# A change to a kernel

A Trainium2 kernel in Tile. Each change is traced through the code before it is run; then its result is given, and at the end why.

## The inputs

From the reference program:

~~~python
D_MODEL = 1024
BATCH = 1
SEQ = 256
DEPTH = 2
N_A_LAYERS = DEPTH // 2
N_B_LAYERS = DEPTH - N_A_LAYERS
CONV_WIDTH = 3
FFN_HIDDEN = -(-8 * D_MODEL // (3 * 256)) * 256
N_HEADS = 16
N_KV_GROUPS = 4
HEADS_PER_GROUP = N_HEADS // N_KV_GROUPS
HEAD_DIM = 64
L_CMP = 32
D_CMP = 16
L_SLC = 64
N_SEL = 16
WINDOW = 512
CMP_HIDDEN = 256
Q_BLOCK = 64
N_KV_SETS = 6
RMS_EPS = 1e-5
NEG_INF = -1e30
FORCE_BONUS = 1e4
DEPTH_2 = 1
ATTN_WIDTH = D_MODEL // 2
ATTN_HEAD_DIM = 64
N_ATTN_HEADS = ATTN_WIDTH // ATTN_HEAD_DIM
MLSTM_WIDTH = D_MODEL - ATTN_WIDTH
N_MLSTM_HEADS = 4
MLSTM_HEAD_DIM = MLSTM_WIDTH // N_MLSTM_HEADS
MLSTM_CHUNK = 64
CONV_WIDTH_2 = 4
DILATED_PATTERNS = ((128, 1), (512, 4), (2048, 16))
ATTN_BLOCK = 128
ATTN_SCALE = ATTN_HEAD_DIM ** -0.5
D_FF = ((8 * D_MODEL // 3 + 255) // 256) * 256
N_MOD = 6
RMS_EPS_2 = 1e-6
IN_COLS = sum(IN_SPLITS)
_drawn_inputs = setup_inputs
def setup_inputs(seed=0):
    out = dict(first_inputs(seed))
    for name, value in second_inputs(seed + 1).items():
        if name != "x":
            out[name + "_2"] = value
    return out
def setup_inputs(seed=0):
    import zlib
    import numpy as np
    out = dict(_drawn_inputs(seed))
    spreads = {}
    factors = {'kv_norm': 7.14,
     'cmp_pe_k': 8.0,
     'cmp_pe_v': 8.0,
     'b_norm': 8.0,
     'f_norm': 2.959,
     'g_mix_2': 4.337,
     'b_conv_2': 64.0,
     'b_igate_2': 200.0,
     'q_norm_g_2': 8.0,
     'k_norm_g_2': 8.0,
     'mlstm_norm_g_2': 19.65,
     'g_ffn_2': 4.078}
    for name, (base, spread) in spreads.items():
        noise = np.random.default_rng([zlib.crc32(name.encode()), seed]).standard_normal(out[name].shape)
        drawn = base * np.exp(spread * noise) if base else spread * noise
        out[name] = __import__('jax').numpy.asarray(drawn.astype(out[name].dtype))
    for name, factor in factors.items():
        out[name] = (out[name] * factor).astype(out[name].dtype)
    return out
~~~

## The kernel

This version passes the check below.

~~~python
import math
from contextlib import ExitStack
import numpy as np
import concourse.bass as bass
import concourse.tile as tile
from concourse import mybir
from concourse._compat import with_exitstack
F32 = mybir.dt.float32
F32R = mybir.dt.float32r
AF = mybir.ActivationFunctionType
OP = mybir.AluOpType
AX = mybir.AxisListType
T, D, F = 256, 1024, 2816
NJ = F // 256
NEG = -1.0e30
SLOPES = [2.0 ** (-8.0 * (h + 1) / 16.0) for h in range(16)]
CFG = dict(raw=4, hl=10, xt=4, s4=6, s2=13, s1=10, mm=2, acc=4, tp=2, cmph=1, q01=2, q21=6, lag1=2, lag2=3,
           ada0=5, adas=1, mch=(6, 3, 4, 7, 5), ach=(0, 1, 2), mlag=(0, 1, 2), alag=(0, 1, 2), dnx=3, mpos=0,
           ptd=0, wch=(4, 5, 6, 7, 0, 1, 2, 3), pab=(6, 3), kvp=1, qp=1, cmpo=(0, 1))
def _pieces():
    p = [("a_in", c, h) for c in (2, 4, 3, 5, 0, 1) for h in range(2)]
    p += [("a_out", c, h) for c in range(2) for h in range(2)]
    for j in range(NJ):
        p += [("gu0", j, h) for h in range(2)] + [("dn0", j, 0)]
    p += [("kv", c, h) for c in range(3) for h in range(2)]
    p += [("w1k", 0, h) for h in range(2)] + [("w1v", 0, h) for h in range(2)]
    p += [("qg", c, h) for c in range(3) for h in range(2)]
    p += [("wo", c, h) for c in range(2) for h in range(2)]
    for j in range(NJ):
        p += [("gu1", j, h) for h in range(2)] + [("dn1", j, 0)]
    p += [("ada", c, h) for c in range(12) for h in range(2)]
    p += [("w_in", c, h) for c in range(8) for h in range(2)]
    p += [("w_out", c, h) for c in range(2) for h in range(2)]
    for j in range(NJ):
        p += [("gu2", j, h) for h in range(2)] + [("dn2", j, 0)]
    return {k: i for i, k in enumerate(p)}
PIECES = _pieces()
WIDTH = {("qg", 1): 304, ("qg", 2): 256, ("w_in", 6): 264, ("w_in", 7): 256}
Q_ORDER = [4 * (2 * (c // 4) + s) + c % 4 for c in range(8) for s in range(2)]
_COLS = [("a_norm", 8), ("f_norm0", 8), ("kv_norm", 8), ("b_norm", 8), ("f_norm1", 8), ("g_mix", 8),
         ("g_ffn", 8), ("a_conv", 24), ("w_conv", 32), ("b_conv", 8), ("mlstm_g", 4), ("q_g", 1),
         ("k_g", 1), ("cT", 8), ("pe_k", 16), ("pe_v", 16), ("b_if", 8)]
COL = {}
_o = 0
for _n, _w in _COLS:
    COL[_n] = slice(_o, _o + _w)
    _o += _w
NCOL = _o
_TABS = [("ident", 128), ("ones", 128), ("R", 256), ("lnc", 256), ("mask", 256), ("triu", 256),
         ("Rc", 32), ("slope", 16), ("qscale", 8)]
TAB = {}
_o = 0
for _n, _w in _TABS:
    TAB[_n] = slice(_o, _o + _w)
    _o += _w
NTAB = _o
def _tables():
    t = np.zeros((128, NTAB), np.float32)
    q = np.arange(128)[:, None]
    k = np.arange(256)[None, :]
    t[:, TAB["ident"]] = np.eye(128)
    t[:, TAB["ones"]] = 1.0
    dist = q + 128 - k
    t[:, TAB["R"]] = np.where(dist >= 0, -dist, NEG)
    c = ((dist >= 0) & (dist <= 128)) * 1.0 + ((dist >= 0) & (dist % 4 == 0)) + ((dist >= 0) & (dist % 16 == 0))
    t[:, TAB["lnc"]] = np.where(c > 0, np.log(np.maximum(c, 1.0)), NEG)
    t[:, TAB["mask"]] = np.where(k >= q, 0.0, NEG)
    t[:, TAB["triu"]] = (k >= q) * 1.0
    rc = np.full((128, 2, 16), NEG)
    n = np.arange(15)[None, :]
    for b in range(2):
        tt = q + 128 * b
        rc[:, b, :15] = np.where(16 * n + 31 <= tt, 16 * n + 15.5 - tt, NEG)
    t[:, TAB["Rc"]] = rc.reshape(128, 32)
    t[:, TAB["slope"]] = np.array([SLOPES[h] for h in Q_ORDER])[None, :]
    for cc in range(8):
        for s in range(2):
            t[s * 64:(s + 1) * 64, TAB["qscale"].start + cc] = 0.125 / SLOPES[Q_ORDER[2 * cc + s]]
    return t
class Net:
    def __init__(self, ctx, tc, wall, cols, tabs, w2, rows, x, out, stop=99, cfg=None):
        self.tc, self.nc = tc, tc.nc
        self.wall, self.rows, self.xin, self.out, self.stop = wall, rows, x, out, stop
        cfg = dict(CFG, **(cfg or {}))
        nc = self.nc
        e = ctx.enter_context
        self.cn = e(tc.tile_pool(name="cn", bufs=1))
        self.wp = e(tc.tile_pool(name="wp", bufs=1))
        self.ac = e(tc.tile_pool(name="ac", bufs=1))
        self.ps = e(tc.tile_pool(name="ps", bufs=1, space=bass.MemoryType.PSUM))
        self.cfg = cfg
        self.cache, self.rawc = {}, {}
        self.x = [self.cn.tile([128, D], F32, name=f"x{b}") for b in range(2)]
        self.ident = self.cn.tile([128, 128], F32, name="ident")
        nc.scalar.dma_start(self.ident, tabs[:, :128])
        self.cols = self.cn.tile([128, NCOL], F32, name="cols")
        nc.scalar.dma_start(self.cols, cols)
        for b in range(2):
            for h in range(2):
                nc.sync.dma_start(self.x[b][:, h * 512:(h + 1) * 512],
                                  x[b * 128:(b + 1) * 128, h * 512:(h + 1) * 512])
            if b == 0:
                self.raw(("a_in", 2, 0), 0)
                self.raw(("a_in", 2, 0), 1)
        self.tabs = self.cn.tile([128, NTAB - 128], F32, name="tabs")
        self.tabs_in = tabs
        self.w2_in = w2
        self.mhalf = self.cn.tile([128, 8], F32, name="mhalf")
        nc.gpsimd.memset(self.mhalf, -0.5)
    def tab(self, n):
        s = TAB[n]
        return self.tabs[:, s.start - 128:s.stop - 128]
    def col(self, n, i=None, m=1):
        s = COL[n]
        return self.cols[:, s] if i is None else self.cols[:, s.start + i:s.start + i + m]
    def s4(self, name, shape=None, dt=F32):
        return self.ac.tile([128, 1056] if shape is None else shape, dt, name=name, tag="s4", bufs=self.cfg["s4"])
    def s2(self, name, shape=None, dt=F32):
        return self.ac.tile([128, 512] if shape is None else shape, dt, name=name, tag="s2", bufs=self.cfg["s2"])
    def s1(self, name, shape=None, dt=F32):
        return self.ac.tile([128, 256] if shape is None else shape, dt, name=name, tag="s1", bufs=self.cfg["s1"])
    def sm(self, name, w, bufs=4):
        return self.ac.tile([128, w], F32, name=name, tag=f"sm_{name}", bufs=bufs)
    def xt(self, name):
        return self.ac.tile([128, 8, 128], F32R, name=name, tag="xt", bufs=self.cfg["xt"])
    def pm(self, shape=None):
        return self.ps.tile(shape or [128, 512], F32, name="pm", tag="pm", bufs=self.cfg["mm"])
    def pa(self, shape=None):
        return self.ps.tile(shape or [128, 512], F32, name="pa", tag="pa", bufs=self.cfg["acc"])
    def pt(self, shape=None):
        return self.ps.tile(shape or [128, 4, 128], F32, name="pt", tag="pt", bufs=self.cfg["tp"])
    def raw(self, key, sub):
        k = key + (sub,)
        if k not in self.rawc:
            n = 2 * WIDTH.get(key[:2], 512)
            t = self.wp.tile([128, n], F32, name="raw", tag="raw", bufs=self.cfg["raw"])
            self.nc.sync.dma_start(t, self.wall[PIECES[key]][:, sub * n:(sub + 1) * n])
            self.rawc[k] = t
        return self.rawc[k]
    def split(self, hi, lo, src):
        return self.nc.scalar.copy(hi, src), self.nc.vector.tensor_sub(lo, src, hi.bitcast(F32))
    def w(self, key, sub):
        k = key + (sub,)
        if k not in self.cache:
            n = 2 * WIDTH.get(key[:2], 512)
            r = self.raw(key, sub)
            if key[0] in ("dn0", "dn1") and 2 * NJ - 4 <= 2 * key[1] + sub < 2 * NJ - 4 + self.cfg["dnx"]:
                hi, lo = self.s4("hi4", [128, n], F32R), self.s4("lo4", [128, n], F32R)
            else:
                hi = self.wp.tile([128, n], F32R, name="hi", tag="hi", bufs=self.cfg["hl"])
                lo = self.wp.tile([128, n], F32R, name="lo", tag="lo", bufs=self.cfg["hl"])
            gain = {"kv": "kv_norm", "qg": "b_norm"}.get(key[0])
            if gain is None:
                self.split(hi, lo, r)
            else:
                for i in range(2):
                    s = slice(i * n // 2, (i + 1) * n // 2)
                    g = self.col(gain, 4 * key[2] + 2 * sub + i)
                    self.nc.scalar.activation(hi[:, s], r[:, s], AF.Copy, scale=g)
                    self.nc.vector.scalar_tensor_tensor(lo[:, s], r[:, s], g, hi[:, s].bitcast(F32), op0=OP.mult,
                                                        op1=OP.subtract)
            self.cache[k] = (hi, lo)
        return self.cache[k]
    def mm3(self, ps, xh, xl, wh, wl, start, stop):
        mm = self.nc.tensor.matmul
        mm(ps, xh, wh, start=start, stop=False)
        mm(ps, xh, wl, start=False, stop=False)
        mm(ps, xl, wh, start=False, stop=stop)
    def proj(self, ps, x, wname, c, kts=range(8), ends=(0, 7)):
        xh, xl = x
        n = WIDTH.get((wname, c), 512)
        for kt in kts:
            hi, lo = self.w((wname, c, kt // 4), (kt % 4) // 2)
            o = (kt % 2) * n
            self.mm3(ps, xh[:, kt, :], xl[:, kt, :], hi[:, o:o + n], lo[:, o:o + n], kt == ends[0], kt == ends[1])
    def pipeline(self, items, stages, lags, hooks={}):
        for i in range(len(items) + lags[-1]):
            if i in hooks:
                hooks[i]()
            for f, lag in zip(stages, lags):
                if 0 <= i - lag < len(items):
                    f(*items[i - lag])
    def rstd_of(self, parts, eps):
        nc = self.nc
        t = self.sm("ms", 1)
        nc.vector.tensor_scalar(t, parts[:, 0:1], parts[:, 1:2], eps, op0=OP.add, op1=OP.add)
        r = self.sm("rstd", 1, bufs=8)
        nc.gpsimd.tensor_tensor(r, t, self.mhalf[:, 0:1], op=OP.pow)
        return r
    def squares(self, b, parts, h):
        j = self.s2("sqj")
        self.nc.scalar.activation(j, self.x[b][:, h * 512:(h + 1) * 512], AF.Square, scale=1.0 / 32.0,
                                  accum_out=parts[:, h:h + 1])
    def transposed(self, src4, evac):
        p = self.pt()
        for i, s in enumerate(src4):
            self.nc.tensor.transpose(p[:, i, :], s, self.ident)
        return evac(p)
    def xT_half(self, b, h, dst, gain=None, src=None, affine=None):
        nc = self.nc
        src = self.x[b] if src is None else src
        p = self.pt()
        for i in range(4):
            k = h * 4 + i
            o = (i if src is not self.x[b] else k) * 128
            nc.tensor.transpose(p[:, i, :], src[:, o:o + 128], self.ident)
        hl = [d[:, h * 4:h * 4 + 4, :] for d in dst]
        if gain is None and affine is None:
            return self.split(*hl, p)
        t = self.s2("xg", [128, 4, 128])
        if affine is None:
            nc.vector.tensor_mul(t, p, gain[:, h * 4:h * 4 + 4].unsqueeze(2).to_broadcast([128, 4, 128]))
        else:
            for i in range(4):
                k = h * 4 + i
                if i % 2:
                    nc.scalar.activation(t[:, i, :], p[:, i, :], AF.Identity, scale=affine[0][:, k:k + 1],
                                         bias=affine[1][:, k:k + 1])
                else:
                    nc.vector.tensor_scalar(t[:, i, :], p[:, i, :], affine[0][:, k:k + 1], affine[1][:, k:k + 1],
                                            op0=OP.mult, op1=OP.add)
        return self.split(*hl, t)
    def norm(self, gain, eps, post=None):
        X, R, parts = {}, {}, {}
        def after(b, h, bank):
            if h == 0:
                X[b] = self.xt("xh"), self.xt("xl")
                parts[b] = self.sm("parts", 2)
            xs = self.x[b][:, h * 512:(h + 1) * 512]
            if bank is not None:
                self.nc.vector.tensor_add(xs, xs, bank)
            self.xT_half(b, h, X[b], gain)
            self.squares(b, parts[b], h)
            if h == 1:
                r = self.rstd_of(parts[b], eps)
                R[b] = post(r) if post else r
        return after, X, R
    def norm_mod(self, aff, eps, gate=None, fin=None):
        nc = self.nc
        X, parts, later = {}, {}, []
        def after(b, h, bank):
            if h == 0:
                parts[b] = self.sm("parts4", 4)
            hs = slice(h * 512, (h + 1) * 512)
            xs = self.x[b][:, hs]
            if gate is None:
                nc.vector.tensor_add(xs, xs, bank)
            else:
                t = self.s2("gy")
                nc.vector.tensor_mul(t, bank, gate[:, hs])
                nc.vector.tensor_add(xs, xs, t)
            self.squares(b, parts[b][:, :2], h)
            if fin is not None:
                nc.vector.tensor_mul(xs, xs, fin[h])
                self.squares(b, parts[b][:, 2:], h)
            if h == 0:
                return
            if fin is None:
                rr = self.rstd_of(parts[b], eps)
            else:
                t, u = self.sm("ms", 1), self.sm("ms", 1)
                nc.vector.tensor_scalar(t, parts[b][:, 0:1], parts[b][:, 1:2], eps, op0=OP.add, op1=OP.add)
                nc.vector.scalar_tensor_tensor(u, t, 1.0e-6, parts[b][:, 2:3], op0=OP.mult, op1=OP.add)
                nc.vector.tensor_add(u, u, parts[b][:, 3:4])
                rr, r = self.sm("rstd", 1, bufs=8), self.sm("rstd", 1, bufs=8)
                nc.gpsimd.tensor_tensor(rr, u, self.mhalf[:, 0:1], op=OP.pow)
                nc.gpsimd.tensor_tensor(r, t, self.mhalf[:, 0:1], op=OP.pow)
            X[b] = self.xt("xh"), self.xt("xl")
            for k in range(2):
                ks = slice(k * 512, (k + 1) * 512)
                xn = self.s2("xn")
                nc.vector.tensor_scalar(xn, self.x[b][:, ks], rr, None, op0=OP.mult)
                self.marks = self.xT_half(b, k, X[b], src=xn, affine=aff)
            if fin is not None:
                later.append((b, r))
        def finish():
            for b, r in later:
                nc.vector.tensor_scalar(self.x[b], self.x[b], r, None, op0=OP.mult)
        return after, X, finish
    def ffn(self, layer, x, rs, after, between=None):
        nc = self.nc
        acc = [[self.pa() for _ in range(2)] for _ in range(2)]
        hts = {}
        def gu(b, j):
            p = self.pm()
            self.proj(p, x[b], f"gu{layer}", j)
            sg, h = self.s1("sg"), self.s1("hh")
            if rs is None:
                nc.scalar.activation(sg, p[:, :256], AF.Silu)
                nc.vector.tensor_mul(h, sg, p[:, 256:])
            else:
                nc.scalar.activation(sg, p[:, :256], AF.Silu, scale=rs[b])
                nc.vector.scalar_tensor_tensor(h, sg, rs[b], p[:, 256:], op0=OP.mult, op1=OP.mult)
            q = self.pt([128, 2, 128])
            for i in range(2):
                nc.tensor.transpose(q[:, i, :], h[:, i * 128:(i + 1) * 128], self.ident)
            hh, hl = self.s1("hth", [128, 2, 128], F32R), self.s1("htl", [128, 2, 128], F32R)
            self.split(hh, hl, q)
            hts[b, j] = (hh, hl)
        def dn(b, j):
            hh, hl = hts.pop((b, j))
            last = j == NJ - 1
            for n, i in ((0, 0), (0, 1), (1, 0), (1, 1)) if last else ((0, 0), (1, 0), (0, 1), (1, 1)):
                hi, lo = self.w((f"dn{layer}", j, 0), i)
                self.mm3(acc[b][n], hh[:, i, :], hl[:, i, :], hi[:, n * 512:(n + 1) * 512],
                         lo[:, n * 512:(n + 1) * 512], j == 0 and i == 0, last and i == 1)
                if last and i == 1:
                    after(b, n, acc[b][n])
        for j in range(NJ):
            gu(0, j)
            if j:
                dn(0, j - 1)
            if j == NJ - 1:
                dn(0, j)
            gu(1, j)
            if j:
                dn(1, j - 1)
            if between:
                between(j)
        dn(1, NJ - 1)
    def mixer_a(self, after):
        nc = self.nc
        def post(r):
            r2 = self.sm("r2", 1)
            nc.vector.tensor_mul(r2, r, r)
            return r, r2
        first, X, RS = self.norm(self.col("a_norm"), 1e-5, post)
        for b in range(2):
            for h in range(2):
                first(b, h, None)
        nc.scalar.dma_start(self.tabs, self.tabs_in[:, 128:])
        cvT = [self.s4(f"cvT{h}", [128, 4, 258]) for h in range(2)]
        for h in range(2):
            nc.gpsimd.memset(cvT[h][:, :, 0:2], 0.0)
        csb = {}
        Y = [(self.xt("yh"), self.xt("yl")) for b in range(2)]
        us = {}
        def conv(b, h):
            u = self.s2("u", [128, 4, 128])
            for i in range(4):
                k = h * 4 + i
                s = 128 * b
                nc.vector.tensor_scalar(u[:, i, :], cvT[h][:, i, s:s + 128], self.col("a_conv", k), None, op0=OP.mult)
                for j in (1, 2):
                    nc.vector.scalar_tensor_tensor(u[:, i, :], cvT[h][:, i, s + j:s + j + 128],
                                                   self.col("a_conv", 8 * j + k), u[:, i, :], op0=OP.mult, op1=OP.add)
            us[b, h] = u
        for c in (2, 4, 3, 5, 0, 1):
            for b in range(2):
                p = self.pm() if b else self.pa()
                self.proj(p, X[b], "a_in", c)
                h = c % 2
                if c in (2, 3):
                    t = self.s2("csb")
                    nc.scalar.activation(t, p, AF.Copy, scale=RS[b][1])
                    csb[b] = t
                elif c in (4, 5):
                    cv = self.s2("cv")
                    nc.vector.tensor_mul(cv, p, csb[b])
                    q = self.pt()
                    for i in range(4):
                        nc.tensor.transpose(q[:, i, :], cv[:, i * 128:(i + 1) * 128], self.ident)
                    nc.scalar.copy(cvT[h][:, :, 2 + 128 * b:130 + 128 * b], q)
                    conv(b, h)
                else:
                    t = self.s2("bsb")
                    nc.scalar.activation(t, p, AF.Copy, scale=RS[b][0])
                    q = self.pt()
                    for i in range(4):
                        nc.tensor.transpose(q[:, i, :], t[:, i * 128:(i + 1) * 128], self.ident)
                    y = self.s2("y", [128, 4, 128])
                    nc.vector.tensor_mul(y, q, us[b, h])
                    self.split(Y[b][0][:, h * 4:h * 4 + 4, :], Y[b][1][:, h * 4:h * 4 + 4, :], y)
        self.outproj(Y, "a_out", after)
    def outproj(self, Y, name, after):
        for c in range(2):
            for b in range(2):
                p = self.pa()
                self.proj(p, Y[b], name, c)
                after(b, c, p)
    def nsa(self, X, R, after):
        nc, cf = self.nc, self.cfg
        tp, cp = nc.tensor.transpose, nc.scalar.copy
        XD = [self.s4("xd", [128, 4, 240]) for _ in range(2)]
        KT = self.s4("kT", [128, 2, 2, 256])
        V = [self.s2("v", [128, 2, 256]) for _ in range(2)]
        QT = {}
        w2 = self.s2("w2", [128, 2, 2, 128])
        nc.scalar.dma_start(w2, self.w2_in)
        for c in range(3):
            for b in range(2):
                p = self.pm() if b or not cf["kvp"] else self.pa()
                self.proj(p, X[b], "kv", c)
                if c == 0:
                    for s in range(2):
                        t = self.s2("dup", [128, 4, 2, 64])
                        nc.scalar.activation(t, p[:, s * 256:(s + 1) * 256].rearrange("p (g d) -> p g d", g=4)
                                             .unsqueeze(2).to_broadcast([128, 4, 2, 64]), AF.Copy, scale=R[b])
                        q = self.pt()
                        for g in range(4):
                            tp(q[:, g, :], t[:, g].rearrange("p a d -> p (a d)"), self.ident)
                        pe = self.col("pe_k" if s == 0 else "pe_v")
                        for half in range(2):
                            hs = slice(half * 64, half * 64 + 64)
                            lo = max(0, 128 * b - 16 * half)
                            hi = min(240, 128 * b + 128 - 16 * half)
                            o = lo - (128 * b - 16 * half)
                            m = (hi - lo) // 16
                            nc.vector.tensor_add(
                                XD[s][hs, :, lo:hi].rearrange("p g (n l) -> p g n l", l=16),
                                q[hs, :, o:o + hi - lo].rearrange("p g (n l) -> p g n l", l=16),
                                pe[hs].unsqueeze(1).unsqueeze(1).to_broadcast([64, 4, m, 16]))
                else:
                    i = c - 1
                    t = self.s2("ksb", [128, 256])
                    nc.scalar.activation(t, p[:, :256], AF.Copy, scale=R[b])
                    nc.vector.tensor_scalar(V[b][:, i, :], p[:, 256:], R[b], None, op0=OP.mult)
                    q = self.pt([128, 2, 128])
                    for g in range(2):
                        tp(q[:, g, :], t[:, g * 128:(g + 1) * 128], self.ident)
                    cp(KT[:, :, i, b * 128:(b + 1) * 128], q)
        KC = self.sm("kc", 64, bufs=1)
        VC = self.s2("vc", [128, 2, 2, 128])
        nc.gpsimd.memset(KC, 0.0)
        nc.gpsimd.memset(VC, 0.0)
        def compress(s):
            xh, xl = self.s4("xdh", [128, 960], F32R), self.s4("xdl", [128, 960], F32R)
            self.split(xh, xl, XD[s].rearrange("p g t -> p (g t)"))
            hp = self.pm([128, 256])
            for l in range(16):
                hi, lo = self.w(("w1k" if s == 0 else "w1v", 0, l // 8), (l % 8) // 4)
                o = (l % 4) * 256
                self.mm3(hp[:60, :], xh[:, l::16], xl[:, l::16], hi[:, o:o + 256], lo[:, o:o + 256], l == 0, l == 15)
            th, hid = self.s1("cth"), self.s1("chid")
            nc.scalar.activation(th[:60, :], hp[:60, :], AF.Tanh, scale=0.5)
            nc.vector.tensor_scalar(th[:60, :], th[:60, :], 0.5, 0.5, op0=OP.mult, op1=OP.add)
            nc.vector.tensor_mul(hid[:60, :], th[:60, :], hp[:60, :])
            q = self.pt([128, 2, 60])
            for hh in range(2):
                tp(q[:, hh, :], hid[:60, hh * 128:(hh + 1) * 128], self.ident[:60, :60])
            h3 = self.sm("hidT", 120, bufs=2).rearrange("p (a c) -> p a c", a=2)
            cp(h3, q)
            if s == 0:
                kp = self.pm([128, 60])
                for hh in range(2):
                    nc.tensor.matmul(kp, w2[:, 0, hh, :], h3[:, hh, :], start=hh == 0, stop=hh == 1)
                for k in range(2):
                    ks = slice(k * 64, (k + 1) * 64)
                    nc.vector.tensor_copy(KC[ks].rearrange("p (a s n) -> p a s n", a=2, s=2)[:, :, k, :15],
                                          kp[ks].rearrange("p (a s n) -> p a s n", a=2, s=2)[:, :, k])
            else:
                vr = self.s2("vr", [128, 2, 2, 2, 2, 32])
                nc.gpsimd.memset(vr, 0.0)
                for hh in range(2):
                    nc.vector.tensor_copy(vr[:, hh, :, :, :, :15],
                                          h3[:, hh].rearrange("p (a s n) -> p a s n", a=2, s=2).unsqueeze(2)
                                          .to_broadcast([128, 2, 2, 2, 15]))
                vp = self.pm([128, 2, 64])
                for a in range(2):
                    for hh in range(2):
                        nc.tensor.matmul(vp[:, a, :], vr[:, hh, a].rearrange("p c s n -> p (c s n)"),
                                         w2[:, 1, hh, :64], start=hh == 0, stop=hh == 1)
                for c2 in range(2):
                    for k in range(2):
                        ps = slice(c2 * 64 + k * 32, c2 * 64 + k * 32 + 32)
                        nc.vector.tensor_copy(VC[ps, :, c2, k * 64:(k + 1) * 64], vp[ps])
        GE = {}
        def query(c, b):
            if c == 1:
                QT[b] = self.s4("qT", [128, 8, 128])
            p = self.pm() if b or not cf["qp"] else self.pa()
            self.proj(p[:, :WIDTH.get(("qg", c), 512)], X[b], "qg", c)
            if c == 1:
                nr = self.sm("nr", 1)
                nc.vector.tensor_scalar(nr, R[b], -1.0, None, op0=OP.mult)
                e = self.sm("ge", 48, bufs=2)
                nc.scalar.activation(e, p[:, 256:304], AF.Exp, scale=nr)
                nc.vector.tensor_scalar(e, e, 1.0, None, op0=OP.add)
                GE[b] = e.rearrange("p (h c) -> p h c", c=3)
            n, k = (4, 0) if c == 0 else (2, 2 + 2 * c)
            t = self.s2("qsb")
            nc.scalar.activation(t[:, :n * 128], p[:, :n * 128], AF.Copy, scale=R[b])
            q = self.pt()
            for i in range(n):
                tp(q[:, i, :], t[:, i * 128:(i + 1) * 128], self.ident)
            nc.vector.tensor_mul(QT[b][:, k:k + n, :], q[:, :n], self.tab("qscale")[:, k:k + n]
                                 .unsqueeze(2).to_broadcast([128, n, 128]))
        query(1, 0)
        compress(0)
        query(1, 1)
        query(0, 0)
        compress(1)
        query(2, 0)
        Y, PCT = {}, {}
        def cmp_branch(b):
            sp = self.pa([128, 8, 2, 16])
            for c in range(8):
                nc.tensor.matmul(sp[:, c], QT[b][:, c, :], KC[:, (c // 4) * 32:(c // 4) * 32 + 32],
                                 start=True, stop=True)
            sc = self.s1("sc", [128, 16, 15])
            Rc = self.tab("Rc").rearrange("p (b n) -> p b n", b=2)[:, b, :15]
            nc.vector.tensor_add(sc, sp.rearrange("p c s n -> p (c s) n")[:, :, :15],
                                 Rc.unsqueeze(1).to_broadcast([128, 16, 15]))
            nc.vector.tensor_mul(sc, sc, self.tab("slope").unsqueeze(2).to_broadcast([128, 16, 15]))
            mx = self.sm("cmx", 16)
            nc.vector.tensor_reduce(mx, sc, AX.X, OP.max)
            nc.vector.tensor_scalar(mx, mx, -1.0e20, None, op0=OP.max)
            nc.vector.tensor_sub(sc, sc, mx.unsqueeze(2).to_broadcast([128, 16, 15]))
            nc.scalar.activation(sc, sc, AF.Exp)
            sw = self.sm("csw", 16)
            nc.vector.tensor_reduce(sw, sc, AX.X, OP.add)
            nc.vector.tensor_scalar(sw, sw, 1.0e-30, None, op0=OP.max)
            nc.vector.tensor_mul(sw, sw, GE[b][:, :, 0])
            nc.vector.reciprocal(sw, sw)
            pc = self.s2("pc", [128, 4, 4, 32])
            nc.gpsimd.memset(pc, 0.0)
            nc.vector.tensor_mul(pc.rearrange("p g i n -> p (g i) n")[:, :, :15], sc,
                                 sw.unsqueeze(2).to_broadcast([128, 16, 15]))
            q = self.pt()
            for g in range(4):
                tp(q[:, g, :], pc[:, g].rearrange("p i n -> p (i n)"), self.ident)
            PCT[b] = self.s2("pcT", [128, 4, 128])
            cp(PCT[b], q)
        for b in range(2):
            nk = 128 * (b + 1)
            Y[b] = (self.xt("oh"), self.xt("ol"))
            ops, st = {}, {}
            def scores(c, s, b=b, nk=nk):
                h = 4 * (2 * (c // 4) + s) + c % 4
                hs = slice(s * 64, s * 64 + 64)
                sp = self.pa([128, 2, nk])
                nc.tensor.matmul(sp, QT[b][hs, c, :], KT[hs, c // 4, :, :nk], start=True, stop=True)
                P = self.s2("P", [128, 2, nk])
                nm, sums = self.sm("nm", 2), self.sm("sums", 2)
                Rt = self.tab("R")[:, 256 - nk:]
                for r in range(2):
                    nc.vector.tensor_tensor_reduce(P[:, r, :], sp[:, r, :], Rt, -SLOPES[h], 3.0e38, OP.add,
                                                   OP.min, nm[:, r:r + 1])
                    nc.scalar.activation(P[:, r, :], P[:, r, :], AF.Exp, bias=nm[:, r:r + 1], scale=-1.0,
                                         accum_out=sums[:, r:r + 1])
                nc.vector.tensor_mul(sums, sums, GE[b][:, 2 * c + s, 1:3])
                nc.vector.reciprocal(sums, sums)
                for r in range(2):
                    nc.vector.tensor_scalar(P[:, r, :], P[:, r, :], sums[:, r:r + 1], None, op0=OP.mult)
                st[c, s] = P
            def turn(c, s, b=b):
                P, nb = st[c, s], b + 1
                q = self.pt([128, 2, nb, 128])
                for r in range(2):
                    for k in range(nb):
                        tp(q[:, r, k, :], P[:, r, k * 128:(k + 1) * 128], self.ident)
                PT = self.s2("PT", [128, 2, nb, 128])
                cp(PT, q)
                st[c, s] = PT
            def values(c, s, b=b):
                g, i, nb, PT = 2 * (c // 4) + s, c % 4, b + 1, st.pop((c, s))
                if c % 4 == 0 and s == 0:
                    ops[0] = self.pm([128, 4, 128])
                o = ops[0][s * 64:s * 64 + 64, i, :]
                for r in range(2):
                    for k in range(nb):
                        nc.tensor.matmul(o, V[k][:, r, g * 64:(g + 1) * 64], PT[:, r, k, :],
                                         start=r == 0 and k == 0, stop=False, skip_group_check=True)
                if s == 1:
                    nc.tensor.matmul(ops[0][:, i, :], VC[:, c // 4, c % 2, :], PCT[b][:, c // 2, :], start=False,
                                     stop=True, skip_group_check=True)
                if i == 3 and s == 1:
                    cs = slice(c - 3, c + 1)
                    self.split(Y[b][0][:, cs, :], Y[b][1][:, cs, :], ops[0])
            hooks = {cf["cmph"]: lambda b=b: cmp_branch(b)}
            if b == 0:
                hooks[cf["q01"]] = lambda: query(0, 1)
                hooks[cf["q21"]] = lambda: query(2, 1)
            self.pipeline([(c, s) for c in range(8) for s in range(2)], (scores, turn, values),
                          (0, cf["lag1"], cf["lag2"]), hooks)
        self.outproj(Y, "wo", after)
    def ada_setup(self):
        nc = self.nc
        t = self.sm("cs0", 8, bufs=1)
        self.cs = self.sm("cs", 8, bufs=1)
        nc.scalar.activation(t, self.col("cT"), AF.Tanh, scale=0.5)
        nc.vector.tensor_scalar(t, t, 0.5, 0.5, op0=OP.mult, op1=OP.add)
        nc.vector.tensor_mul(self.cs, t, self.col("cT"))
        self.mod = self.sm("mod", 48, bufs=1)
        self.gt = [self.cn.tile([128, D], F32, name=f"gt{i}") for i in range(2)]
    def ada(self, n):
        nc = self.nc
        acc = self.s2("ada")
        nc.gpsimd.memset(acc, 0.0)
        nc.scalar.dma_start(acc[0:1, :], self.rows[0:1, D + n * 512:D + (n + 1) * 512])
        for k in range(8):
            r = self.raw(("ada", n, k // 4), (k % 4) // 2)
            nc.vector.scalar_tensor_tensor(acc, r[:, (k % 2) * 512:(k % 2) * 512 + 512], self.cs[:, k:k + 1], acc,
                                           op0=OP.mult, op1=OP.add)
        part, h = divmod(n, 2)
        p = self.pt([128, 512])
        if part in (2, 5):
            nc.tensor.matmul(p, self.tab("ones"), acc, start=True, stop=True)
            nc.scalar.copy(self.gt[part // 3][:, h * 512:(h + 1) * 512], p)
        else:
            for j in range(4):
                nc.tensor.matmul(p[:, j:j + 1], acc[:, j * 128:(j + 1) * 128], self.tab("ones")[:, 0:1],
                                 start=True, stop=True)
            nc.vector.tensor_copy(self.mod[:, n * 4:n * 4 + 4], p[:, :4])
    def affine(self, shift, scale, gain):
        g = self.sm("G", 8, bufs=2)
        self.nc.vector.tensor_scalar(g, self.mod[:, scale * 8:scale * 8 + 8], 1.0, None, op0=OP.add)
        self.nc.vector.tensor_mul(g, g, gain)
        return g, self.mod[:, shift * 8:shift * 8 + 8]
    def mixer_b(self, X, after, finish):
        nc = self.nc
        tp, cp, mm = nc.tensor.transpose, nc.scalar.copy, nc.tensor.matmul
        V = nc.vector
        marks = self.marks
        gi, sp = {}, {}
        def gates(b, p):
            gi[b] = self.sm("gi", 8, bufs=2)
            V.tensor_add(gi[b], p, self.col("b_if"))
        def softplus(b):
            f = gi[b][:, 4:8]
            e, u, d, l = (self.sm(n, 4, bufs=2) for n in ("ge_", "gu_", "gd_", "gl_"))
            V.scalar_tensor_tensor(d, f, -1.0, f, op0=OP.mult, op1=OP.max)
            nc.scalar.activation(e, d, AF.Exp, scale=-1.0)
            V.tensor_scalar(u, e, 1.0, None, op0=OP.add)
            nc.scalar.activation(l, u, AF.Ln)
            V.tensor_scalar(d, u, -1.0, None, op0=OP.add)
            V.tensor_sub(d, e, d)
            V.reciprocal(u, u)
            V.tensor_mul(d, d, u)
            V.tensor_add(l, l, d)
            V.tensor_scalar(d, f, -1.0, 0.0, op0=OP.mult, op1=OP.max)
            sp[b] = self.sm("sp", 4, bufs=2)
            V.tensor_add(sp[b], l, d)
        nM, ac, eG = self.s1("nM"), self.sm("acol", 8, bufs=1), self.sm("eG", 8, bufs=1)
        def gate_rows():
            triu = self.tab("triu")
            rp = self.pa([128, 2, 256])
            for kind in range(2):
                for b in range(2):
                    o = rp[0:4, kind, b * 128:(b + 1) * 128]
                    if kind == 0:
                        mm(o, gi[b][:, 0:4], self.ident, start=True, stop=False)
                    for k in range(b + 1):
                        mm(o, sp[k], triu[:, (b - k) * 128:(b - k) * 128 + 128], start=kind == 1 and k == 0, stop=k == b)
            bufs = [self.s2(f"scan{i}") for i in range(3)]
            for t in bufs:
                nc.gpsimd.memset(t[0:4, 0:128], 0.0)
            V.tensor_copy(bufs[0][0:4, 128:384], rp[0:4, 0, :])
            src = 0
            for i in range(8):
                d = 1 << i
                dst = 1 + i % 2
                V.tensor_max(bufs[dst][0:4, 128:384], bufs[src][0:4, 128:384], bufs[src][0:4, 128 - d:384 - d])
                src = dst
            M = bufs[src][0:4, 128:384]
            G = self.s1("G")
            V.tensor_scalar(nM[0:4, :], M, -1.0, None, op0=OP.mult)
            V.tensor_add(G[0:4, :], rp[0:4, 1, :], nM[0:4, :])
            q = self.pt([128, 2, 2, 4])
            for b in range(2):
                tp(q[:, 0, b, :], bufs[0][0:4, 128 + b * 128:256 + b * 128], self.ident[0:4, 0:4])
                tp(q[:, 1, b, :], G[0:4, b * 128:(b + 1) * 128], self.ident[0:4, 0:4])
            V.tensor_copy(ac, q[:, 0].rearrange("p a b -> p (a b)"))
            nc.scalar.activation(eG, q[:, 1].rearrange("p a b -> p (a b)"), AF.Exp)
        CI = [self.s4(f"ci{i}", [128, 4, 259]) for i in range(2)]
        QK = [self.s4(f"qk{i}", [128, 4, 256]) for i in range(2)]
        QA, KA = self.s4("qa", [128, 4, 256]), self.s4("ka", [128, 4, 256])
        for i in range(2):
            nc.gpsimd.memset(CI[i][:, :, 0:3], 0.0)
        qgs = self.sm("qgs", 1, bufs=1)
        V.tensor_scalar(qgs, self.col("q_g"), 0.125, None, op0=OP.mult)
        VA, VM, OG = {}, {}, {}
        Y = [(self.xt("zh"), self.xt("zl")) for b in range(2)]
        def conv(b, i):
            u = self.s2("cu", [128, 4, 128])
            s = 128 * b
            for k in range(4):
                f = 4 * i + k
                V.tensor_scalar(u[:, k, :], CI[i][:, k, s:s + 128], self.col("w_conv", f), self.col("b_conv", f),
                                op0=OP.mult, op1=OP.add)
                for j in (1, 2, 3):
                    V.scalar_tensor_tensor(u[:, k, :], CI[i][:, k, s + j:s + j + 128], self.col("w_conv", 8 * j + f),
                                           u[:, k, :], op0=OP.mult, op1=OP.add)
            nc.scalar.activation(QK[i][:, :, s:s + 128], u, AF.Silu)
        ml = {}
        def heads(b, pr):
            nb = b + 1
            tb = slice(b * 128, (b + 1) * 128)
            for hh in range(2):
                h = 2 * pr + hh
                ss = self.pa([128, 2, 2, 128])
                for k in range(nb):
                    mm(ss[:, 0, k, :], QK[1][:, h, k * 128:(k + 1) * 128], QK[0][:, h, tb], start=True, stop=True)
                mm(ss[:, 1, 0, :], self.ident[0:4, h:h + 1].to_broadcast([4, 128]), nM[0:4, tb], start=True, stop=True)
                Dt = self.s1("Dt", [128, 2, 128])
                V.tensor_add(Dt[:, b, :], ss[:, 1, 0, :], self.tab("mask")[:, :128])
                if b:
                    nc.scalar.activation(Dt[:, 0, :], ss[:, 1, 0, :], AF.Exp, bias=ac[:, h:h + 1])
                nc.scalar.activation(Dt[:, b, :], Dt[:, b, :], AF.Exp, bias=ac[:, 4 * b + h:4 * b + h + 1])
                SD = self.s1("SD", [128, 2, 128])
                V.scalar_tensor_tensor(SD[:, :nb], ss[:, 0, :nb], 128 ** -0.5, Dt[:, :nb], op0=OP.mult,
                                       op1=OP.mult)
                ml[b, h] = SD
        def mix(b, pr):
            nb = b + 1
            ph = self.pa([128, 2, 130])
            ml[b, pr, "ph"] = ph
            for hh in range(2):
                h = 2 * pr + hh
                for k in range(nb):
                    mm(ph[:, hh, :129], ml[b, h][:, k, :], VM[k][:, h, :129], start=k == 0, stop=k == nb - 1)
            den, s2 = self.sm("den", 2), self.sm("ssq", 2)
            V.tensor_scalar(s2, ph[:, :, 128], -1.0, None, op0=OP.mult)
            V.tensor_max(den, ph[:, :, 128], s2)
            V.tensor_max(den, den, eG[:, 4 * b + 2 * pr:4 * b + 2 * pr + 2])
            V.reciprocal(den, den)
            for hh in range(2):
                j = self.s1("sqh", [128, 128])
                nc.scalar.activation(j, ph[:, hh, :128], AF.Square, scale=den[:, hh:hh + 1],
                                     accum_out=s2[:, hh:hh + 1])
            V.tensor_scalar(s2, s2, 1.0 / 128.0, 1.0e-6, op0=OP.mult, op1=OP.add)
            rr = self.sm("rr", 2)
            nc.gpsimd.tensor_tensor(rr, s2, self.mhalf[:, 0:2], op=OP.pow)
            V.scalar_tensor_tensor(rr, rr, 0.5, den, op0=OP.mult, op1=OP.mult)
            hm = self.s1("hm", [128, 2, 128])
            for hh in range(2):
                h = 2 * pr + hh
                V.scalar_tensor_tensor(hm[:, hh, :], ph[:, hh, :128], rr[:, hh:hh + 1],
                                       OG[b][:, h * 128:(h + 1) * 128], op0=OP.mult, op1=OP.mult)
            ml[b, pr] = hm
        def turn_m(b, pr):
            q = self.pt([128, 2, 128])
            for hh in range(2):
                tp(q[:, hh, :], ml[b, pr][:, hh, :], self.ident)
            ht = self.s1("hmT", [128, 2, 128])
            V.tensor_mul(ht, q, self.col("mlstm_g")[:, 2 * pr:2 * pr + 2].unsqueeze(2).to_broadcast([128, 2, 128]))
            fs = slice(4 + 2 * pr, 6 + 2 * pr)
            self.split(Y[b][0][:, fs, :], Y[b][1][:, fs, :], ht)
        def attend(b):
            nk, nb = 128 * (b + 1), b + 1
            st, ops = {}, {}
            def scores(c):
                sps = [self.pa([128, nk]) for _ in range(2)]
                P = self.s2("P", [128, 2, nk])
                nm, sums = self.sm("nm", 2), self.sm("sums", 2)
                for s in range(2):
                    hs = slice(s * 64, s * 64 + 64)
                    mm(sps[s], QA[hs, c, b * 128:(b + 1) * 128], KA[hs, c, :nk], start=True, stop=True)
                for s in range(2):
                    V.tensor_tensor_reduce(P[:, s, :], sps[s], self.tab("lnc")[:, 256 - nk:], -1.0, 3.0e38,
                                           OP.add, OP.min, nm[:, s:s + 1])
                    nc.scalar.activation(P[:, s, :], P[:, s, :], AF.Exp, bias=nm[:, s:s + 1], scale=-1.0,
                                         accum_out=sums[:, s:s + 1])
                V.reciprocal(sums, sums)
                for s in range(2):
                    V.tensor_scalar(P[:, s, :], P[:, s, :], sums[:, s:s + 1], None, op0=OP.mult)
                st[c] = P
            def turn(c):
                q = self.pt([128, 2, nb, 128])
                for s in range(2):
                    for k in range(nb):
                        tp(q[:, s, k, :], st[c][:, s, k * 128:(k + 1) * 128], self.ident)
                st[c] = self.s2("PT", [128, 2, nb, 128])
                cp(st[c], q)
            def values(c):
                if c == 0:
                    ops[0] = self.pm([128, 4, 128])
                for s in range(2):
                    h = 2 * c + s
                    for k in range(nb):
                        mm(ops[0][s * 64:s * 64 + 64, c, :], VA[k][:, h * 64:(h + 1) * 64], st[c][:, s, k, :],
                           start=k == 0, stop=k == nb - 1)
                if c == 3:
                    self.split(Y[b][0][:, :4, :], Y[b][1][:, :4, :], ops[0])
            self.pipeline([(c,) for c in range(4)], (scores, turn, values), self.cfg["alag"])
        def chunk(c):
            for b in range(2):
                p = self.pa() if b == 0 and c in self.cfg["pab"] else self.pm()
                self.proj(p[:, :WIDTH.get(("w_in", c), 512)], X[b], "w_in", c)
                tb = slice(b * 128, (b + 1) * 128)
                if c in (3, 4):
                    t = self.s2("cin")
                    cp(t, p)
                    q = self.pt()
                    for i in range(4):
                        tp(q[:, i, :], t[:, i * 128:(i + 1) * 128], self.ident)
                    cp(CI[c - 3][:, :, 3 + b * 128:131 + b * 128], q)
                    conv(b, c - 3)
                elif c == 5:
                    VM[b] = self.s2("vm", [128, 4, 130])
                    nc.gpsimd.memset(VM[b][:, :, 128:130], 1.0)
                    cp(VM[b][:, :, :128], p.rearrange("p (h d) -> p h d", h=4))
                elif c in (0, 1):
                    sq = self.s2("qsq")
                    nc.scalar.activation(sq, p, AF.Square, scale=0.125)
                    ss = self.sm("qss", 8)
                    V.tensor_reduce(ss, sq.rearrange("p (h d) -> p h d", h=8), AX.X, OP.add)
                    V.tensor_scalar(ss, ss, 1.0e-6, None, op0=OP.add)
                    r = self.sm("qr", 8)
                    nc.gpsimd.tensor_tensor(r, ss, self.mhalf, op=OP.pow)
                    t = self.s2("qn")
                    V.tensor_mul(t.rearrange("p (h d) -> p h d", h=8), p.rearrange("p (h d) -> p h d", h=8),
                                 r.unsqueeze(2).to_broadcast([128, 8, 64]))
                    q = self.pt()
                    for i in range(4):
                        tp(q[:, i, :], t[:, i * 128:(i + 1) * 128], self.ident)
                    nc.scalar.activation((QA if c == 0 else KA)[:, :, tb], q, AF.Copy,
                                         scale=qgs if c == 0 else self.col("k_g"))
                elif c == 2:
                    VA[b] = self.s2("va")
                    cp(VA[b], p)
                else:
                    if c == 6:
                        gates(b, p[:, 256:264])
                        OG[b] = self.s2("og")
                    o = OG[b][:, (c - 6) * 256:(c - 5) * 256]
                    nc.scalar.activation(o, p[:, :256], AF.Tanh, scale=0.5)
                    V.tensor_scalar(o, o, 1.0, None, op0=OP.add)
        mch, ach = self.cfg["mch"], self.cfg["ach"]
        for c in mch[:-1]:
            chunk(c)
        with self.tc.issue_after(marks[0].ins), self.tc.issue_after(marks[1].ins):
            for b in range(2):
                softplus(b)
            gate_rows()
            finish()
        chunk(mch[-1])
        for c in ach[:self.cfg["mpos"]]:
            chunk(c)
        self.pipeline([(b, pr) for b in range(2) for pr in range(2)], (heads, mix, turn_m), self.cfg["mlag"])
        for c in ach[self.cfg["mpos"]:]:
            chunk(c)
        for b in range(2):
            attend(b)
        for c in range(2):
            for b in range(2):
                p = self.pa()
                self.proj(p, Y[b], "w_out", c, kts=(4, 5, 6, 7, 0, 1, 2, 3), ends=(4, 3))
                after(b, c, p)
@with_exitstack
def kernel_body(ctx, tc, wall, cols, tabs, w2, rows, x, out, stop=99, cfg=None):
    nc = tc.nc
    n = Net(ctx, tc, wall, cols, tabs, w2, rows, x, out, stop, cfg)
    def dump():
        for b in range(2):
            nc.sync.dma_start(out[b * 128:(b + 1) * 128, :], n.x[b])
    after, X, RS = n.norm(n.col("f_norm0"), 1e-5)
    n.mixer_a(after)
    if stop == 1:
        return dump()
    n.ada_setup()
    after, X1, R1 = n.norm(None, 1e-5)
    a0, st = n.cfg["ada0"], n.cfg["adas"]
    first = {min(NJ - 1, st + i * (NJ - 1) // a0): i for i in range(a0)} if a0 else {}
    assert len(first) == a0
    n.ffn(0, X, RS, after, between=lambda j: n.ada(first[j]) if j in first else None)
    if stop == 2:
        return dump()
    after, X, RS = n.norm(n.col("f_norm1"), 1e-5)
    n.nsa(X1, R1, after)
    if stop == 3:
        return dump()
    fin = [n.s2(f"fin{h}") for h in range(2)]
    for h in range(2):
        nc.scalar.dma_start(fin[h], bass.AP(tensor=rows.tensor, offset=rows.offset + h * 512, ap=[[0, 128], [1, 512]]))
    hook = {}
    after, X1, finish = n.norm_mod(hook, 1e-5, fin=fin)
    def between(j):
        if a0 + j < 12:
            n.ada(a0 + j)
        if a0 + j == 12:
            hook[0], hook[1] = n.affine(0, 1, n.col("g_mix"))
    n.ffn(1, X, RS, after, between)
    if stop in (4, 5):
        finish()
        return dump()
    aff = n.affine(3, 4, n.col("g_ffn"))
    after, X, _ = n.norm_mod(aff, 1e-6, gate=n.gt[0])
    n.mixer_b(X1, after, finish)
    if stop == 6:
        return dump()
    def last(b, h, bank):
        hs = slice(h * 512, (h + 1) * 512)
        t = n.s2("gy")
        nc.vector.tensor_mul(t, bank, n.gt[1][:, hs])
        nc.vector.tensor_add(t, t, n.x[b][:, hs])
        nc.sync.dma_start(out[b * 128:(b + 1) * 128, hs], t)
    n.ffn(2, X, None, last)
def _proj(w, cols):
    w = w[:, cols]
    n = w.shape[1]
    out = np.zeros((2, 128, 2048), np.float32)
    out[:, :, :4 * n] = w.reshape(2, 4, 128, n).transpose(0, 2, 1, 3).reshape(2, 128, 4 * n)
    return out
def _gu(wg, wu, j):
    s = slice(j * 256, (j + 1) * 256)
    w = np.concatenate([wg[:, s], wu[:, s]], axis=1)
    return w.reshape(2, 4, 128, 512).transpose(0, 2, 1, 3).reshape(2, 128, 2048)
def _down(w, j):
    return w[j * 256:(j + 1) * 256].reshape(2, 128, 1024).transpose(1, 0, 2).reshape(128, 2048)
def _w1(w):
    return w.reshape(2, 16, 64, 256).transpose(0, 2, 1, 3).reshape(128, 2, 2048).transpose(1, 0, 2)
def _layout(i):
    i = {k: np.asarray(v) for k, v in i.items()}
    wall = np.empty((len(PIECES), 128, 2048), np.float32)
    qg = i["b_w_qg"][0]
    qcols = np.concatenate([np.arange(h * 64, (h + 1) * 64) for h in Q_ORDER])
    src = {"a_in": i["a_w_in"][0], "a_out": i["a_w_out"][0], "kv": i["w_kv"], "qg": qg,
           "wo": i["b_w_o"][0][qcols], "ada": i["w_ada_2"][0], "w_in": i["w_in_2"][0], "w_out": i["w_out_2"][0]}
    gcols = np.concatenate([1024 + 3 * h + np.arange(3) for h in Q_ORDER])
    special = {("qg", 0): qcols[:512], ("qg", 1): np.concatenate([qcols[512:768], gcols]), ("qg", 2): qcols[768:],
               ("w_in", 6): np.concatenate([np.arange(3072, 3328), np.arange(3584, 3592)]),
               ("w_in", 7): np.arange(3328, 3584)}
    gu = {0: (i["f_w_gu"][0][:, :F], i["f_w_gu"][0][:, F:], i["f_w_down"][0]),
          1: (i["f_w_gu"][1][:, :F], i["f_w_gu"][1][:, F:], i["f_w_down"][1]),
          2: (i["w_gate_2"][0], i["w_up_2"][0], i["w_down_2"][0])}
    for (n, c, h), at in PIECES.items():
        if h:
            continue
        if n in src:
            wall[at:at + 2] = _proj(src[n], special.get((n, c), slice(c * 512, (c + 1) * 512)))
        elif n.startswith("gu"):
            wall[at:at + 2] = _gu(gu[int(n[2])][0], gu[int(n[2])][1], c)
        elif n.startswith("dn"):
            wall[at] = _down(gu[int(n[2])][2], c)
        else:
            wall[at:at + 2] = _w1(i["cmp_" + n[:2] + "_" + n[2]])
    def fm(v):
        return v.reshape(-1, 128).T
    cols = np.zeros((128, NCOL), np.float32)
    def pe(v):
        return v.reshape(2, 16, 64).transpose(0, 2, 1).reshape(128, 16)
    vals = {"a_norm": fm(i["a_norm"][0]), "f_norm0": fm(i["f_norm"][0]), "kv_norm": fm(i["kv_norm"]),
            "b_norm": fm(i["b_norm"][0]), "f_norm1": fm(i["f_norm"][1]), "g_mix": fm(i["g_mix_2"][0]),
            "g_ffn": fm(i["g_ffn_2"][0]), "a_conv": fm(i["a_conv"][0]), "w_conv": fm(i["w_conv_2"][0]),
            "b_conv": fm(i["b_conv_2"][0]), "mlstm_g": fm(i["mlstm_norm_g_2"][0]),
            "q_g": np.tile(i["q_norm_g_2"][0], 2)[:, None], "k_g": np.tile(i["k_norm_g_2"][0], 2)[:, None],
            "cT": fm(i["c_2"][0]), "pe_k": pe(i["cmp_pe_k"]), "pe_v": pe(i["cmp_pe_v"]),
            "b_if": np.tile(np.concatenate([i["b_igate_2"][0], i["b_fgate_2"][0]])[None], (128, 1))}
    for n, v in vals.items():
        cols[:, COL[n]] = v
    w2 = np.stack([np.concatenate([i["cmp_w2_k"]] * 2, axis=1), np.concatenate([i["cmp_w2_v"]] * 2, axis=1)])
    w2 = np.ascontiguousarray(w2.reshape(2, 2, 128, 128).transpose(2, 0, 1, 3))
    rows = np.concatenate([i["final_norm"], i["b_ada_2"][0]])[None]
    return {"wall": wall, "cols": cols, "tabs": _tables(), "w2": w2,
            "rows": np.ascontiguousarray(rows), "x": np.ascontiguousarray(i["x"][0])}
def kernel(**inputs):
    import concourse.bacc as _bacc
    from concourse.bass_utils import run_bass_kernel_spmd as _run
    nc = _bacc.Bacc("TRN2", target_bir_lowering=False, num_devices=1)
    arrays, args = {}, []
    for name, a in _layout(inputs).items():
        arrays[f"in_{name}_dram"] = a
        args.append(nc.dram_tensor(f"in_{name}_dram", a.shape, mybir.dt.from_np(a.dtype), kind="ExternalInput").ap())
    args.append(nc.dram_tensor("out_0_dram", (T, D), F32, kind="ExternalOutput").ap())
    with tile.TileContext(nc) as tc:
        kernel_body(tc, *args)
    r = _run(nc, [arrays], core_ids=[0])
    return r.results[0]["out_0_dram"].reshape(1, T, D)
~~~

## The check

Each version is built for the chip and then run in the instruction-level simulator with its race detector on. The run must end, and the outputs must be finite and agree with the reference within bounds. A version can fail by a data race, a semaphore race, a deadlock, NaN or inf, wrong values, a read of memory that it has not written, or a refusal by the build. The simulator fills memory that was never written with NaN and refuses most reads of bytes that still belong to an earlier tile. Tile gives a tile its slot at its first write; tiles of one tag take their slots in the order in which the code first writes them, while other ready work may be reordered; a deadlock over slots is found when the kernel is built.

## Change 1, to the kernel above

~~~diff
--- before.py
+++ after.py
@@ -14,9 +14,9 @@
 NJ = F // 256
 NEG = -1.0e30
 SLOPES = [2.0 ** (-8.0 * (h + 1) / 16.0) for h in range(16)]
-CFG = dict(raw=4, hl=10, xt=4, s4=6, s2=13, s1=10, mm=2, acc=4, tp=2, cmph=1, q01=2, q21=6, lag1=2, lag2=3,
-           ada0=5, adas=1, mch=(6, 3, 4, 7, 5), ach=(0, 1, 2), mlag=(0, 1, 2), alag=(0, 1, 2), dnx=3, mpos=0,
-           ptd=0, wch=(4, 5, 6, 7, 0, 1, 2, 3), pab=(6, 3), kvp=1, qp=1, cmpo=(0, 1))
+CFG = dict(raw=5, hl=10, xt=4, s4=6, s2=14, s1=10, mm=2, acc=4, tp=2, cmph=1, q01=4, q21=4, lag1=2, lag2=3,
+           ada0=4, adas=1, mch=(6, 7, 3, 4, 5), ach=(0, 1, 2), mlag=(0, 1, 3), alag=(0, 2, 3), dnx=1, mpos=0,
+           pab=(6, 3, 7), kvp=1, qp=1)
 def _pieces():
     p = [("a_in", c, h) for c in (2, 4, 3, 5, 0, 1) for h in range(2)]
     p += [("a_out", c, h) for c in range(2) for h in range(2)]
~~~

### Trace

1. The diff has one hunk, in `CFG`.
   - `raw` 4→5 and `s2` 13→14 add SBUF slots.
   - `q01` 2→4 and `q21` 6→4 move the two late query hooks in `nsa`.
   - `ada0` 5→4 shifts the modulation work.
   - `mch` puts chunk 7 second; `pab` gains 7.
   - `mlag` becomes (0,1,3) and `alag` (0,2,3).
   - `dnx` 3→1 moves two split pairs in each of `dn0` and `dn1` from tag `s4` to tags `hi`/`lo`.
   - `ptd`, `wch` and `cmpo` are removed.

2. Removed keys: is any still read? The printed reads are `cmph`, `q01`, `q21`, `lag1`, `lag2`, `kvp`, `qp`, `pab`, `mch`, `ach`, `mpos`, `mlag`, `alag`, `dnx`, `ada0`, `adas` and the pool counts. None is a removed key.

3. Space in bytes per partition, with sizes rounded up to 32.
   - `cn`: x 8192, ident 512, cols 174×4→704, tabs 1208×4=4832, mhalf 32, gt 8192; 22464 in all.
   - `wp`: 5×4096 + 2×10×4096 = 102400.
   - `s4`: 6×4160 (the `ci` tile, 4×259×4=4144) = 24960. `s2`: 14×2080 (`vm`) = 29120. `s1`: 10240. `xt`: 16384.
   - The `sm` tags come to about 4704.
   - The total is about 210272. The Trainium skill's SBUF page gives about 208 KiB usable, which is 212992. It fits by roughly 2.7 KB.

4. `ada0=4`: `first` gets keys 1+0, 1+10//4=3, 1+20//4=6 and 1+30//4=8. These are four distinct keys, so the assert holds. In the second FFN, `a0 + j` runs 4..11 for j=0..7, and j=8 fills `hook`. `after` first reads `hook` at `dn(0, 10)` inside j=10, so it is filled by then.

5. `dnx=1`: only index 18 (j=9, sub 0) uses `s4`. In the last trip the live `hi` slots are gu10 (4), dn9 sub 1 (1) and dn10 (2), seven of ten. Slots do not run out.

6. `mch=(6, 7, 3, 4, 5)`: chunk 7 reads `OG[b]`, created by chunk 6 under `if c == 6:`. It writes columns 256..511, and its `pa` bank is freed by the Tanh. Chunk 5 stays last, ahead of `mix`, which reads `VM`.

7. `mlag=(0,1,3)`: does tag `s1` run dry? At i=3 the lasting tiles are `nM`, SD(2)×2, SD(3)×2, hm(0) and hm(1), seven in all. `mix` adds two `sqh`, released after their Square, and hm(2); that is ten at most. For `alag=(0,2,3)`, up to three `P` and two `PT` sit beside two `VA` in 14 `s2` slots; `scores` drains its two `pa` banks itself.

8. `q01` and `q21`: for b=0 the code runs `hooks[cf["q01"]] = lambda: query(0, 1)` and then `hooks[cf["q21"]] = lambda: query(2, 1)`. `hooks` is a dict keyed by trip number. With both values 4, the second assignment replaces the first. It starts as {1: cmp_branch}, becomes {1, 4: query(0,1)} and ends as {1, 4: query(2,1)}. `pipeline` calls `hooks[4]()` once, so only `query(2, 1)` runs.

9. Is `query(0, 1)` called elsewhere? Ahead of the loop stand `query(1, 0)`, `query(1, 1)`, `query(0, 0)` and `query(2, 0)`. For b=1 no query hook is added. It never runs.

10. What it would have written: `n, k = (4, 0) if c == 0 else (2, 2 + 2 * c)`. `query(1,1)` allocates `QT[1]` and writes planes 4..5; `query(2,1)` writes 6..7. Planes 0..3 of `QT[1]` (2 KiB per partition) have no writer. The tile holds a slot through its first write, so nothing stops at allocation.

11. The readers: at b=1, `scores(0, 0)` multiplies `QT[b][hs, c, :]` with c=0, and trips 0..7 use c=0..3. `cmp_branch(1)` in trip 1 also reads `QT[1][:, 0, :]` onward. All are unconditional. The `s4` slot was used earlier by FFN or mixer tiles, so the bytes are another tile's remains. That is a refused stale read rather than merely a wrong number; if it were let through, attention rows 128..255 would be wrong.

12. Could a deadlock come earlier at build? Omitting a query only removes work: `s4` holds at most XD×2, KT, QT[0] and two `xd` splits, six, and QT[1] follows release of that split pair. Nothing found blocks.

13. The colliding hook key is certain on every schedule. The forecast is a read of unwritten planes of `QT[1]`, ahead of any NaN or value comparison.

Verdict before the run: it reads memory that it has not written, or goes out of bounds (chance of passing: 2 in 100).

### Result

The version read memory that it had not written, or went out of bounds.

~~~text
RuntimeError: Attempt to read data for sbuf tensor qT_3041 (id: 582) accessed memory that's potentially conflicting with
  - xd_2559 (line 117, id: 497)
~~~

## Trying a fix

Steps 8 to 11 found this fault: `qT_3041` is `QT[1]`, whose planes 0..3 lost their writer to the shared key 4, and `xd_2559` is the earlier `s4` tile there. A repair must run both hooks on trip 4; a list of pairs also protects `cmph`.

~~~diff
--- before.py
+++ after.py
@@ -174,8 +174,9 @@
             o = (kt % 2) * n
             self.mm3(ps, xh[:, kt, :], xl[:, kt, :], hi[:, o:o + n], lo[:, o:o + n], kt == ends[0], kt == ends[1])
-    def pipeline(self, items, stages, lags, hooks={}):
+    def pipeline(self, items, stages, lags, hooks=()):
         for i in range(len(items) + lags[-1]):
-            if i in hooks:
-                hooks[i]()
+            for at, hook in hooks:
+                if at == i:
+                    hook()
             for f, lag in zip(stages, lags):
                 if 0 <= i - lag < len(items):
@@ -568,8 +569,8 @@
                     cs = slice(c - 3, c + 1)
                     self.split(Y[b][0][:, cs, :], Y[b][1][:, cs, :], ops[0])
-            hooks = {cf["cmph"]: lambda b=b: cmp_branch(b)}
+            hooks = [(cf["cmph"], lambda b=b: cmp_branch(b))]
             if b == 0:
-                hooks[cf["q01"]] = lambda: query(0, 1)
-                hooks[cf["q21"]] = lambda: query(2, 1)
+                hooks.append((cf["q01"], lambda: query(0, 1)))
+                hooks.append((cf["q21"], lambda: query(2, 1)))
             self.pipeline([(c, s) for c in range(8) for s in range(2)], (scores, turn, values),
                           (0, cf["lag1"], cf["lag2"]), hooks)
~~~

Trip 4 now runs `query(0, 1)` and then `query(2, 1)`, so all eight planes of `QT[1]` are written before b=1. At that trip `ops[0]` holds one of two `pm` banks; the queries take the other in turn. The `qg` splits 0 and 2 fill eight of ten `hi`/`lo` slots. Later settings, such as `mlag` with ten `s1` tiles, have not yet been reached by a run, a moderate risk. Chance of passing: 88 in 100.

The patched version passed the check.

The pass confirms that the collision was the fault: both queries run and every line of change 1 stays, so the patch cures it; the patched version was not run on a chip. "must run both hooks on trip 4" is too strong: distinct keys cure it as well. The ten `s1` tiles were no open risk: the build had already settled those slots. `first`, also keyed by trip, has its `assert`.

## Why change 1 failed

The deciding rule is the code's own: a dict keeps one value per key, and `pipeline` calls what `hooks[i]` holds at the end. Before the change, `cmph=1`, `q01=2` and `q21=6` gave three distinct keys; nothing else in those lines kept them apart.

A chip would be harmed too (not run): no instruction computes planes 0..3 of `QT[1]`, so attention for rows 128..255 would use an `xd` tile's remains.

The trace in hindsight. Step 8 decided it, with steps 9 to 11 following the lost query to its readers.

Two details are false. Step 11 gives the remains to "FFN or mixer tiles"; the message names an `xd` tile, which `nsa` itself creates. Step 12 says "QT[1] follows release of that split pair"; the earlier owner is `xd`, not `xdh` or `xdl`. `XD[0]` is free once its `split` has read it, so the slot need not wait for the pair.

The recount agrees on 210272 bytes in step 3, `ada0` keys 1, 3, 6 and 8 in step 4, and four unwritten planes of 2 KiB in all in step 10. The failing run got past the build, which settles the space and slot-deadlock doubts of steps 3, 5, 7 and 12. The patched version passed, so the check found no second fault behind the first.

To carry over. When a tuning change sets trip numbers that serve as dict keys for hooks, check that all keys in that dict stay distinct. For a dropped hook, list the planes it alone wrote and their readers.
